# A change to a kernel

A Trainium2 kernel in raw Bass. Each change is traced through the code before it is run; then its result is given, and at the end why.

## The inputs

From the reference program:

~~~python
D_MODEL = 1024
BATCH = 1
SEQ = 256
DEPTH = 2
CHUNK = 64
Q_BLOCK = 128
RMS_EPS = 1e-6
FOX_HEADS = 4
FOX_HEAD_DIM = 64
DSA_HEADS = 4
DSA_HEAD_DIM = 64
DSA_KV_RANK = 128
IDX_HEADS = 8
IDX_HEAD_DIM = 32
IDX_TOPK = 256
RWKV_HEADS = 8
RWKV_HEAD_DIM = 64
RWKV_W_LORA = 64
RWKV_A_LORA = 64
RWKV_V_LORA = 32
RWKV_G_LORA = 128
RWKV_LN_EPS = 64e-5
FOX_W = FOX_HEADS * FOX_HEAD_DIM
DSA_W = DSA_HEADS * DSA_HEAD_DIM
RWKV_W = RWKV_HEADS * RWKV_HEAD_DIM
N_BRANCH = 3
GATE_W = N_BRANCH * D_MODEL
D_FF_DENSE = 2816
N_EXPERTS = 8
TOP_K_EXPERTS = 2
D_FF_EXPERT = 3584
FOX_COLS = (FOX_W, FOX_W, FOX_W, FOX_HEADS)
DSA_COLS = (DSA_W, DSA_KV_RANK, IDX_HEADS * IDX_HEAD_DIM, IDX_HEAD_DIM, IDX_HEADS)
RWKV_COLS = (RWKV_W, RWKV_W, RWKV_W, RWKV_W_LORA, RWKV_A_LORA, RWKV_G_LORA)
FOX_IN = sum(FOX_COLS)
DSA_IN = sum(DSA_COLS)
RWKV_IN = sum(RWKV_COLS)
D_IN = FOX_IN + DSA_IN + RWKV_IN + GATE_W
kernel_name = "hybrid_fox_dsa_rwkv7_moe_trunk"
~~~

The reference program's inputs, by name, type and shape:

~~~text
x: float32 [1, 256, 1024]
w_in: float32 [2, 1024, 6316]
b_gate: float32 [2, 3072]
g_mix: float32 [2, 1024]
fox_f_bias: float32 [2, 4]
dsa_kv_norm: float32 [2, 128]
dsa_w_uk: float32 [2, 4, 64, 128]
dsa_w_uv: float32 [2, 4, 128, 64]
rwkv_mu: float32 [2, 1792]
rwkv_w0: float32 [2, 512]
rwkv_w_up: float32 [2, 64, 512]
rwkv_a0: float32 [2, 512]
rwkv_a_up: float32 [2, 64, 512]
rwkv_g_up: float32 [2, 128, 512]
rwkv_k_k: float32 [2, 512]
rwkv_k_a: float32 [2, 512]
rwkv_r_k: float32 [2, 8, 64]
rwkv_ln_g: float32 [2, 512]
rwkv_ln_b: float32 [2, 512]
vres_down: float32 [1, 1024, 32]
vres_mu: float32 [1, 32]
vres_up: float32 [1, 32, 512]
vres_v0: float32 [1, 512]
p_fox: float32 [2, 256, 1024]
p_dsa: float32 [2, 256, 1024]
p_rwkv: float32 [2, 512, 1024]
w_out: float32 [2, 1024, 1024]
g_ffn: float32 [2, 1024]
ffn_w_gate: float32 [1, 1024, 2816]
ffn_w_up: float32 [1, 1024, 2816]
ffn_w_down: float32 [1, 2816, 1024]
router_w: float32 [1, 1024, 8]
router_b: float32 [1, 8]
moe_w_gate: float32 [1, 8, 1024, 3584]
moe_w_up: float32 [1, 8, 1024, 3584]
moe_w_down: float32 [1, 8, 3584, 1024]
g_final: float32 [1024]
~~~

## The kernel

This version passes the check below. Parts that the changes do not touch are left out, as marked.

~~~python
from contextlib import ExitStack
import concourse.bass as bass
from concourse import mybir
F32 = mybir.dt.float32
I32 = mybir.dt.int32
ALU = mybir.AluOpType
ACT = mybir.ActivationFunctionType
AX = mybir.AxisListType.X
P = 128
D = 1024
KD = D // P
T = 256
NT = T // P
DEPTH = 2
CHUNK = 64
EPS = 1e-6
FH, DH, RH, IH = 4, 4, 8, 8
HD = 64
TOPK = min(256, T // 4)
W_FOX = FH * HD
W_DSA = DH * HD
W_RW = RH * HD
KV = 128
FOX0 = 0
DSA0 = 3 * W_FOX + FH
RW0 = DSA0 + W_DSA + KV + IH * 32 + 32 + IH
GATE0 = RW0 + 3 * W_RW + 64 + 64 + 128
FF = 2816
NE = 8
FFE = 3584
NITEM = 16
LN_EPS = 64e-5
DECAY = 0.6065306597126334
NEG = -1e30
SLOT = KD * 512
CAP = 96
NG = CAP // 32
HALVES = ((0, 512), (2048, 384))
NLOAD = 24
def trunk(nc, a, out):
    ctx = ExitStack()
    with ctx:
        base = (nc.sbuf_base + 63) // 64 * 64
        end = nc.sbuf_usable_end
        cursor = [base]
        def place(name, shape, at=None, dt=F32):
            n = 4
            for s in shape[1:]:
                n *= s
            if at is None:
                at = cursor[0]
                cursor[0] = (at + n + 31) // 32 * 32
            assert at + n <= end, (name, at + n, end)
            return nc.alloc_sbuf_tensor_at(name, shape, dt, offset=at)
        def overlay(at, limit, items):
            made = {}
            for name, shape in items:
                n = 4
                for s in shape[1:]:
                    n *= s
                made[name] = place(name, shape, at)
                at += (n + 31) // 32 * 32
                assert at <= limit, (name, at, limit)
            return made
        ident = place("ident", [P, P])
        ones = place("ones", [P, P])
        blk = place("blk", [P, P])
# ... lines 68 to 73 left out
        pidx = place("pidx", [P, 1])
        cst = place("cst", [P, 8])
        rs = place("rs", [P, T])
        VA = place("VA", [P, P])
        VB = place("VB", [P, 64])
# ... lines 79 to 96 left out
        NS, NSE = 3, 8
# ... lines 98 to 157 left out
        E = overlay(moe0, end, [("ht", [P, NT, D]), ("xg", [P, KD, CAP]), ("Ys", [P, NG, 256]),
                                ("SpT", [P, NG, T]), ("Sl", [P, NT, CAP]), ("Sp", [P, NT, NG, 4, 32]),
                                ("lg", [P, NT, NE]), ("mr", [P, NT, NE]), ("sl", [P, NT, NE]),
                                ("eqr", [P, NT, NE]), ("csr", [P, NT, NE]), ("nr", [P, 4]),
# ... lines 162 to 170 left out
        F = overlay(lora0, lora1, [("gs", [P, NG, 512]), ("av", [P, NG, 512])])
        gs, av = F["gs"], F["av"]
        aT = place("aT", [P, NG, 4, P], sq0)
        banks = [ctx.enter_context(nc.psum_tensor(f"bank{i}", [P, 512], F32)) for i in range(8)]
        def sem(name):
            return ctx.enter_context(nc.semaphore(name))
        S = {n: sem(n) for n in (
# ... lines 178 to 191 left out
        def need(eng, name, value):
            assert value > 0
            eng.wait_ge(S[name], value)
        def stepper(eng, name):
            n = [0]
            def step(ins):
                ins.then_inc(S[name], 1)
                n[0] += 1
            def sync():
                if n[0]:
                    eng.wait_ge(S[name], n[0])
            return step, sync
# ... lines 204 to 206 left out
        def open_bank(pe, name):
            b = turn[0] % 8
            turn[0] += 1
            if fills[b]:
                pe.wait_ge(bank_done[b], fills[b])
            fills[b] += 1
            filling[name] = (b, fills[b])
            return banks[b]
        def close_bank(ins, name):
            ins.then_inc(bank_full[filling[name][0]], 1)
        def take(eng, name):
            b, n = filling[name]
            eng.wait_ge(bank_full[b], n)
            return banks[b]
        def done(ins, name):
            ins.then_inc(bank_done[filling[name][0]], 1)
        def need_sb(eng, name):
            b, n = filling[name]
            eng.wait_ge(bank_done[b], n)
# ... lines 226 to 228 left out
        def open_slot(pe, name):
            s = sturn[0] % NS
            sturn[0] += 1
            loads[s] += 1
            load_at[name] = (s, loads[s])
            pe.wait_ge(slot_full[s], 16 * loads[s])
            return slots[s]
        released = {}
        def free_slot(name, bank_name):
            b, n = filling[bank_name]
            released[name] = (bank_full[b], n)
        w_in = a["w_in"]
        def c3(t, k, n):
            return t[:, 0:k * n].rearrange("p (k n) -> p k n", k=k)
        def v2(bank):
            return bank[:, :].rearrange("p (m t) -> p m t", m=2)
        def v4(bank):
            return bank[:, :].rearrange("p (m t) -> p m t", m=4)
        block = ctx.enter_context(nc.Block())
        DOWN0 = FF // 512 + 1
        GI = 2
        DI = FF // 512
        loop_fill = {}
        @block.tensor
        def _(pe):
# ... lines 254 to 269 left out
            def norm(n):
                b = open_bank(pe, f"ss{n}")
                need(pe, "sq_ready", n + 1)
                for k in range(KD):
                    ins = mm(b[:, 0:T], ones[:, :], sq[:, k, :], start=k == 0, stop=k == KD - 1)
                close_bank(ins, f"ss{n}")
                need(pe, "h_ready", KD * (n + 1))
            def unit(o, w, c, n, rhs=h, nk=KD):
                for k in range(nk):
                    ins = mm(o, w[:, k, c:c + n], rhs[:, k, :], start=k == 0, stop=k == nk - 1)
                return ins
            def pair(name, w, c, wide=P):
                b = v2(open_bank(pe, name))
                unit(b[:, 0, :], w, c, P)
                ins = unit(b[:, 1, :], w, c + P, P)
                close_bank(ins, name)
                return ins
            def tokens(o, w, c, n):
                for tt in range(NT):
                    for k in range(KD):
                        ins = mm(o[:, tt, 0:n], h[:, k, tt * P:(tt + 1) * P], w[:, k, c:c + n],
                                 start=k == 0, stop=k == KD - 1)
                return ins
# ... lines 293 to 306 left out
            for l in range(DEPTH):
                L = f"{l}"
# ... lines 309 to 610 left out
                for nm, src, nk, ready in (("pf", oF, 2, 1), ("pd", oD, 2, 2), ("pr", yT, 4, 3)):
                    if nm == "pf":
# ... lines 613 to 615 left out
                        off = 0
                    elif nm == "pd":
                        need_sb(pe, L + "do")
                        off = 2
                    else:
                        w = c3(open_slot(pe, L + "pb"), 4, D)
                        need(pe, "o_ready", l + 1)
# ... lines 623 to 632 left out
                    if nm != "pf":
                        free_slot(L + ("pa" if nm == "pd" else "pb"), f"{l}{nm}3")
                need(pe, "merged", 4 * (l + 1))
                for s in range(2):
# ... lines 637 to 644 left out
                if l == 0:
# ... lines 646 to 650 left out
                    def dense(i, nf, first, last):
# ... lines 652 to 667 left out
                        for m in range(KD):
                            for k in range(nf):
                                ins = mm(v2(banks[4 + m // 2])[:, m % 2, :], w[:, k, m * P:(m + 1) * P],
                                         hid[:, k, :], start=first and k == 0, stop=last and k == nf - 1,
                                         skip_group_check=True)
                        ins.then_inc(S["down_done"], 1)
                    for bi in range(4, 8):
                        mm(banks[bi][:, :], cst[:, 0:1].broadcast_to([P, P]), cst[:, 0:1].broadcast_to([P, 512]),
                           start=True, stop=False, skip_group_check=True).then_inc(bank_full[bi], 1)
                    with pe.Fori(0, DI) as i:
# ... lines 678 to 687 left out
            br = b[:, 0:2 * NE].rearrange("p (t e) -> p t e", t=2)
            for tt in range(NT):
                for k in range(KD):
                    mm(br[:, tt, :], h[:, k, tt * P:(tt + 1) * P], w_rt[:, k, :], start=k == 0, stop=False)
                ins = mm(br[:, tt, :], ones[0:1, :], b_rt[:, :], start=False, stop=True)
            close_bank(ins, "rt")
            for tt in range(NT):
                for g in range(2):
                    n = f"ht{tt}{g}"
                    b = v4(open_bank(pe, n))
                    for j in range(4):
                        k = 4 * g + j
                        ins = nc.tensor.transpose(b[:, j, :], h[:, k, tt * P:(tt + 1) * P], ident[:, :])
                    close_bank(ins, n)
            need(pe, "route_c", 1)
# ... lines 703 to 707 left out
            close_bank(mm(b[:, 2 * NE:3 * NE], ones[:, :], sl[:, 1, :], start=False, stop=True), "cn")
            need(pe, "route_t", 1)
            b = open_bank(pe, "it")
            mm(b[:, 0:NITEM], ecol[:, 0:1].broadcast_to([P, P]), ident[:, 0:NITEM], start=True, stop=True)
            close_bank(mm(b[:, NITEM:2 * NITEM], ecol[:, 1:2].broadcast_to([P, P]), ident[:, 0:NITEM],
                          start=True, stop=True), "it")
            for i in range(4):
                need_sb(pe, f"ht{i // 2}{i % 2}")
            while turn[0] % 8:
                turn[0] += 1
            loop_fill["e"] = (list(fills), list(loads))
            for bi in range(8):
                pe.wait_ge(bank_done[bi], fills[bi])
            pe.wait_ge(S["tab_ready"], 2)
            items = pe.value_load(tab[0:1, NITEM:NITEM + 1], min_val=1, max_val=NITEM - 1)
            def gather():
                for half in range(2):
                    b = banks[half]
                    for j in range(4):
                        m = 4 * half + j
                        for tt in range(NT):
                            ins = mm(b[:, j * CAP:(j + 1) * CAP], ht[:, tt, m * P:(m + 1) * P], Sl[:, tt, :],
                                     start=tt == 0, stop=tt == NT - 1)
                    ins.then_inc(S["xg_full"], 1)
            pe.wait_ge(S["sel_item"], 1)
            gather()
            with pe.Fori(0, items) as i:
                def slot(n):
                    si, r = n % NSE, n // NSE
                    pe.wait_ge(slot_full[si], i * 48 + 16 * (loads[si] + r + 1))
                    return slots[si]
                def project(full, n0, width, b0, free):
                    for q in range(4):
                        w = c3(slot(n0 + q), 2, 4 * width)
                        for g in range(NG):
                            if q == 0 and free is not None:
                                free(g)
                            for kk in range(2):
                                k = 2 * q + kk
                                for p in range(4):
                                    ins = mm(banks[b0 + g][32 * p:32 * p + 32, 0:width], xg[:, k, 32 * g:32 * g + 32],
                                             w[:, kk, p * width:(p + 1) * width], start=k == 0, stop=k == KD - 1)
                            if q == 3 and g < NG - 1:
                                ins.then_inc(S[full], 1)
                        ins.then_inc(S["slots_used"], 1)
                def turned(half):
                    nb_ = HALVES[half][1] // P
                    for g in range(NG):
                        pe.wait_ge(S["av_done"], i * 6 + (3 + 3 * half + g + 1))
                        for b in range(nb_):
                            ins = nc.tensor.transpose(banks[3 + g][:, b * P:(b + 1) * P], av[:, g, b * P:(b + 1) * P],
                                                      ident[:, :])
                        ins.then_inc(S["t_full"], 1)
                def down(half, n0, q):
                    nb_ = HALVES[half][1] // P
                    w = c3(slot(n0 + q), nb_, D)
                    for g in range(NG):
                        if q == 0:
                            pe.wait_ge(S["aT_done"], i * 6 + (3 * half + g + 1))
                        o = banks[7][:, 0:256] if g == 2 else banks[6][:, 256 * g:256 * g + 256]
                        for b in range(nb_):
                            for p in range(4):
                                ins = mm(o[32 * p:32 * p + 32, :], aT[:, g, b, 32 * q:32 * q + 32],
                                         w[:, b, 256 * p:256 * p + 256],
                                         start=half == 0 and q == 0 and b == 0 and g != 1,
                                         stop=half == 1 and q == 3 and b == nb_ - 1, skip_group_check=True)
                        if half == 1 and q == 3 and g == 1:
                            ins.then_inc(S["d_full"], 1)
                    ins.then_inc(S["slots_used"], 1)
                def gate_bank(g):
                    if g == 0:
                        pe.wait_ge(S["xg_done"], i * 2 + 2)
                    elif g == 2:
                        pe.wait_ge(S["x_done"], i * 4 + 1)
                def up_bank(g):
                    pe.wait_ge(S["x_done"], i * 4 + (g + 2))
                def gate_bank_again(g):
                    pe.wait_ge(S["gs_done"], i * 6 + (g + 1))
                project("gate_full", 0, 512, 0, gate_bank)
                project("up_full", 4, 512, 3, up_bank)
                project("gate_full", 8, 384, 0, gate_bank_again)
                turned(0)
                for q in range(4):
                    down(0, 12, q)
                project("up_full", 16, 384, 3, None)
                turned(1)
                for q in range(4):
                    down(1, 20, q)
                    if q == 0:
                        pe.wait_ge(S["sel_item"], i + 2)
                        gather()
                        for g in range(NG):
                            o = banks[3][:, 0:256] if g == 2 else banks[2][:, 256 * g:256 * g + 256]
                            for tt in range(NT):
                                ins = nc.tensor.transpose(o[:, tt * P:(tt + 1) * P],
                                                          Sp[:, tt, g, :, :].rearrange("p r c -> p (r c)"), ident[:, :])
                            if g:
                                ins.then_inc(S["spt_full"], 1)
                pe.wait_ge(S["spt_done"], i * 2 + 2)
                pe.wait_ge(S["ys_act"], i + 1)
                pe.wait_ge(S["ys_dve"], i + 1)
                for j in range(2):
                    for g in range(NG):
                        for p in range(4):
                            ins = mm(v2(banks[2 + p])[:, j, :], Ys[32 * p:32 * p + 32, g, j * P:(j + 1) * P],
                                     SpT[32 * p:32 * p + 32, g, :], start=g == 0, stop=g == NG - 1)
                            if j == 1 and g == NG - 1:
                                ins.then_inc(S["s_full"], 1)
            n = 2 * DEPTH
            need(pe, "sq_ready", n + 1)
            for k in range(KD):
                ins = mm(banks[7][:, 0:T], ones[:, :], sq[:, k, :], start=k == 0, stop=k == KD - 1)
            ins.then_inc(S["y_item"], 1)
            need(pe, "h_ready", KD * (n + 1))
            for tt in range(NT):
                for g in range(2):
                    b = v4(banks[2 * tt + g])
                    for j in range(4):
                        k = 4 * g + j
                        ins = nc.tensor.transpose(b[:, j, :], h[:, k, tt * P:(tt + 1) * P], ident[:, :])
                    ins.then_inc(S["yscat"], 1)
        @block.sync
        def _(sp):
            def vec(tile, row, ap):
                n = ap.shape[0]
                sp.dma_start(rows[row:row + n, tile, :], ap).then_inc(S["rows_in"], 16)
            def lk(ap):
                return ap.rearrange("l (k p) -> (l k) p", p=P)
            sp.dma_start(xt[:, :, :], a["x"][0].rearrange("(t p) d -> p t d", p=P)).then_inc(S["x_in"], 16)
            vec(0, 0, lk(a["g_mix"]))
            vec(0, 16, lk(a["g_ffn"]))
            vec(0, 32, a["g_final"].rearrange("(k p) -> k p", p=P))
# ... lines 840 to 850 left out
            sp.dma_start(b_rt[:, :], a["router_b"]).then_inc(S["rows_in"], 16)
            def load(name, width, views):
                s, n = load_at[name]
                if (s, n - 1) in before:
                    sm, v = before[(s, n - 1)]
                    sp.wait_ge(sm, v)
                for i, (dst, src) in enumerate(views(slots[s])):
                    assert i == 0
                    sp.dma_start(dst, src).then_inc(slot_full[s], 16)
            before = {load_at[n]: released[n] for n in released}
            def columns(l, c0, n):
                src = w_in[l].rearrange("(k p) n -> p k n", p=P)[:, :, c0:c0 + n]
                return lambda t: [(c3(t, KD, n), src)]
# ... lines 864 to 878 left out
            for l in range(DEPTH):
                L = f"{l}"
# ... lines 881 to 908 left out
                def branch(parts):
                    def views(t):
                        return parts(t)
                    return views
# ... lines 913 to 954 left out
            md = a["moe_w_down"][0].rearrange("e (k p) n -> e p k n", p=P)
            def expert(e, free):
                n = 0
                for t_, half in ((mg, 0), (mu, 0), (mg, 1), (md, 0), (mu, 1), (md, 1)):
                    c0, width = HALVES[half]
                    nb_ = width // P
                    for q in range(4):
                        if t_ is md:
                            r0 = c0 // P + nb_ * q
                            src = t_[bass.ds(e, 1), :, r0:r0 + nb_, :]
                            dst = c3(slots[n % NSE], nb_, D)
                        else:
                            src = t_[bass.ds(e, 1), :, 2 * q:2 * q + 2, c0:c0 + 4 * width]
                            dst = c3(slots[n % NSE], 2, 4 * width)
                        free(n)
                        sp.dma_start(dst, src.rearrange("o p k n -> (o p) k n")).then_inc(slot_full[n % NSE], 16)
                        n += 1
            def first_free(n):
                if n >= NSE:
                    sp.wait_ge(S["slots_used"], n - NSE + 1)
# ... lines 975 to 977 left out
            with sp.Fori(0, rest) as i:
                e = sp.value_load(tab[0:1, bass.ds(i + 1, 1)], min_val=0, max_val=NE - 1)
                def free(n):
                    sp.wait_ge(S["slots_used"], i * NLOAD + (NLOAD + n - NSE + 1))
                expert(e, free)
            sp.wait_ge(S["out_tok"], 4)
            sp.dma_start(out[0].rearrange("(t p) d -> p t d", p=P), xt[:, :, :]).then_inc(S["stored"], 16)
            sp.wait_ge(S["stored"], 16)
        @block.gpsimd
        def _(gp):
            count, sync = stepper(gp, "pool_step")
            def step(ins):
                count(ins)
                sync()
            sel = nc.gpsimd.affine_select
            nc.gpsimd.memset(fbias[:, :], 0.0).then_inc(S["fb_zero"], 1)
            step(nc.gpsimd.memset(ident[:, :], 0.0))
            step(nc.gpsimd.memset(ones[:, :], 1.0))
            step(nc.gpsimd.memset(blk[:, :], 0.0))
            step(nc.gpsimd.memset(upper[:, :, :], 1.0))
            step(nc.gpsimd.memset(level[:, :, :], 0.0))
            step(nc.gpsimd.memset(fmask[:, :, :], 0.0))
            step(nc.gpsimd.memset(dmask[:, :, :], 0.0))
            step(nc.gpsimd.memset(cst[:, 0:1], 0.0))
            step(nc.gpsimd.memset(cst[:, 1:2], EPS))
            step(nc.gpsimd.memset(cst[:, 2:3], 1e-12))
            step(nc.gpsimd.memset(cst[:, 3:4], LN_EPS))
            step(nc.gpsimd.memset(cst[:, 4:5], 1.0))
            step(nc.gpsimd.iota(iota_i[:, :], pattern=[[1, P]], base=0, channel_multiplier=0))
            step(nc.gpsimd.iota(pidx_i[:, :], pattern=[[0, 1]], base=0, channel_multiplier=1))
            sync()
            step(nc.gpsimd.tensor_copy(iota[:, :], iota_i[:, :]))
            step(nc.gpsimd.tensor_copy(pidx[:, :], pidx_i[:, :]))
            step(nc.gpsimd.memset(blk[0:64, 0:64], 1.0))
            step(nc.gpsimd.memset(blk[64:128, 64:128], 1.0))
            step(nc.gpsimd.memset(dmask[0:64, 0, 64:128], NEG))
            step(nc.gpsimd.memset(dmask[0:64, 1, 192:256], NEG))
            for lv in range(7):
                bs = 1 << lv
                step(nc.gpsimd.memset(level[:, lv, :].rearrange("p (n b) -> p n b", b=2 * bs)[:, :, bs:], 1.0))
            step(sel(out=ident[:, :], in_=ident[:, :], compare_op=ALU.not_equal, fill=1.0, base=0,
                     pattern=[[-1, P]], channel_multiplier=1))
            for q in range(4):
                step(sel(out=upper[:, q, :], in_=upper[:, q, :], compare_op=ALU.is_ge if q % 2 else ALU.is_gt,
                         fill=0.0, base=0, pattern=[[1, P]], channel_multiplier=-1))
            for qt in range(NT):
# ... lines 1024 to 1038 left out
            sync()
            nc.gpsimd.memset(cst[:, 5:6], 0.0).then_inc(S["consts"], 1)
            for l in range(DEPTH):
                s_, n_ = load_at[f"{l}w1"]
                gp.wait_ge(slot_full[s_], 16 * n_)
                src = c3(slots[s_], KD, 260)[:, :, 256:260]
                if l:
                    need(gp, "merged", 4 * l)
                step(nc.gpsimd.memset(wf[:, :, :], 0.0))
                step(nc.gpsimd.tensor_copy(wf[:, :, 0:4], src))
                nc.gpsimd.tensor_copy(wf[:, :, 64:68], src).then_inc(S["f_w"], 1)
                s_, n_ = load_at[f"{l}w3"]
                gp.wait_ge(slot_full[s_], 16 * n_)
                src = c3(slots[s_], KD, 296)[:, :, 256:288]
                for q in range(4):
                    ins = nc.gpsimd.tensor_copy(wrep[:, :, 32 * q:32 * q + 32], src)
                    if q < 3:
                        step(ins)
                ins.then_inc(S["ik_w"], 1)
                need(gp, "ar_ready", l + 1)
                need_sb(gp, f"{l}vt1")
                need_sb(gp, f"{l}bo1")
                for lev in range(7):
                    for g in range(4):
                        if lev == 0:
                            for m in range(4 * g, 4 * g + 4):
                                need_sb(gp, f"{l}B{m}")
                        elif lev == 1:
                            need_sb(gp, f"{l}x0{g}")
                        else:
                            take(gp, f"{l}x{lev - 1}{g}")
                        nc.gpsimd.tensor_tensor(Lo[:, 4 * g:4 * g + 4, :], Bm[:, 4 * g:4 * g + 4, 0, :],
                                                level[:, lev:lev + 1, :].broadcast_to([P, 4, P]),
                                                ALU.mult).then_inc(S["lo_ready"], 1)
        @block.scalar
        def _(act):
            A = nc.scalar.activation
            step, sync = stepper(act, "scalar_step")
            need(act, "consts", 1)
            need(act, "smallw_in", 16 * 13)
            def copy(o, i, scale=1.0):
                return A(o, i, ACT.Copy, scale=scale)
            def evac(name, o, sel=lambda b: b[:, :], scale=1.0):
                b = take(act, name)
                done(copy(o, sel(b), scale), name)
            def norm_sq(n):
                need(act, "x_ready", n + 1)
                A(sq[:, :, :], x[:, :, :], ACT.Square, scale=1 / 32).then_inc(S["sq_ready"], 1)
            def norm_std(n):
                b = take(act, f"ss{n}")
                done(A(rs[:, :], b[:, 0:T], ACT.Sqrt, bias=cst[:, 1:2]), f"ss{n}")
            def exps(n, l):
                for part, buf in enumerate((L0, L1b)):
                    need(act, "max_ready", 2 * n + part + 1)
                    for hh in range(4):
                        A(buf[:, hh, :], buf[:, hh, :], ACT.Exp, bias=st[:, 2 * (n % 2) + part, 1, hh:hh + 1],
                          scale=0.125, accum_out=st[:, 2 * (n % 2) + part, 2, hh:hh + 1]
                          ).then_inc(S["exp_ready"], 1)
            for l in range(DEPTH):
                L = f"{l}"
# ... lines 1099 to 1116 left out
                need(act, "fox_e", l + 1)
                A(ft[:, :], ft[:, :], ACT.Ln, bias=cst[:, 4:5]).then_inc(S["fox_l"], 1)
                for i in range(8):
                    n = f"{l}rel{i // 4}{i % 4}"
# ... lines 1121 to 1125 left out
                b = take(act, L + "css")
                done(A(crin[:, :], b[:, 0:T], ACT.Sqrt, bias=cst[:, 1:2]), L + "css")
                evac(L + "ql0", ql[:, 0:4:2, :], v2)
                evac(L + "ql1", ql[:, 1:4:2, :], v2)
# ... lines 1130 to 1168 left out
                for g in range(2):
                    b = take(act, f"{l}ks{g}")
                    done(A(kstd[:, 2 * g:2 * g + 2, :], v2(b), ACT.Sqrt, bias=cst[:, 2:3]), f"{l}ks{g}")
                evac(f"{l}vt0", vt[:, 0, :])
                evac(f"{l}vt1", vt[:, 1, :])
# ... lines 1174 to 1193 left out
                for g in range(2):
                    b = take(act, f"{l}gv{g}")
                    done(A(ysq[:, 2 * g:2 * g + 2, :], v2(b), ACT.Sqrt, bias=cst[:, 3:4]), f"{l}gv{g}")
                fl, _, _ = loop_fill[f"g{l}"]
                with act.Fori(0, GI) as i:
# ... lines 1199 to 1210 left out
                    def silu(i, nf):
                        for g in range(nf // 2):
                            act.wait_ge(bank_full[g], i + (fl[g] + 1))
                            act.wait_ge(bank_done[2 + g], i + fl[2 + g])
                            A(hsig[:, 2 * g:2 * g + 2, :], v2(banks[g]), ACT.Silu).then_inc(bank_done[g], 1)
# ... lines 1216 to 1227 left out
            with act.Fori(0, items) as i:
                def silu(half):
                    width = HALVES[half][1]
                    for g in range(NG):
                        if g < NG - 1:
                            act.wait_ge(S["gate_full"], i * 4 + (2 * half + g + 1))
                        else:
                            act.wait_ge(S["slots_used"], i * NLOAD + (4, 12)[half])
                        act.wait_ge(S["av_done"], i * 6 + (3 * half + g + 1))
                        A(gs[:, g, 0:width], banks[g][:, 0:width], ACT.Silu).then_inc(S["gs_done"], 1)
                def turned(half):
                    width = HALVES[half][1]
                    for g in range(NG):
                        act.wait_ge(S["t_full"], i * 6 + (3 * half + g + 1))
                        A(aT[:, g, 0:width // P, :], banks[3 + g][:, 0:width].rearrange("p (b c) -> p b c", c=P),
                          ACT.Copy).then_inc(S["aT_done"], 1)
# ... lines 1244 to 1246 left out
                turned(1)
                act.wait_ge(S["spt_full"], i * 2 + 1)
                A(SpT[:, 0:2, :], v2(banks[2]), ACT.Copy).then_inc(S["spt_done"], 1)
                act.wait_ge(S["spt_full"], i * 2 + 2)
                A(SpT[:, 2, :], banks[3][:, 0:256], ACT.Copy).then_inc(S["spt_done"], 1)
                act.wait_ge(S["d_full"], i + 1)
                A(Ys[:, 0:2, :], v2(banks[6]), ACT.Copy).then_inc(S["ys_act"], 1)
            n = 2 * DEPTH
            need(act, "x_final", 1)
            A(sq[:, :, :], x[:, :, :], ACT.Square, scale=1 / 32).then_inc(S["sq_ready"], 1)
            need(act, "y_item", 1)
            A(rs[:, :], banks[7][:, 0:T], ACT.Sqrt, bias=cst[:, 1:2]).then_inc(S["fin_ready"], 1)
            for tt in range(NT):
                need(act, "yscat", 2 * tt + 1)
                A(xt[:, tt, 0:512], banks[2 * tt][:, :], ACT.Copy).then_inc(S["out_tok"], 1)
        @block.vector
        def _(dve):
            V = nc.vector
            tt_ = V.tensor_tensor
            step, sync = stepper(dve, "vector_step")
            def col(t, c):
                return t[:, c:c + 1]
# ... lines 1269 to 1280 left out
            need(dve, "smallw_in", 16 * 13)
            V.memset(cst[:, 6:7], 0.0).then_inc(S["x_ready"], 1)
            def norm(n, g0):
                need_sb(dve, f"ss{n}")
                step(V.reciprocal(rs[:, :], rs[:, :]))
                sync()
                for k in range(KD):
                    V.scalar_tensor_tensor(out=h[:, k, :], in0=x[:, k, :], scalar=col(VA, g0 + k), in1=rs[:, :],
                                           op0=ALU.mult, op1=ALU.mult).then_inc(S["h_ready"], 1)
            def scores(l, nm, n, mask):
                for part, (buf, nk) in enumerate(((L0, P), (L1b, T))):
# ... lines 1292 to 1300 left out
                    sync()
                    V.tensor_scalar(s_[:, 1, :], s_[:, 0, :], -0.125, None, ALU.mult).then_inc(S["max_ready"], 1)
                for part, (buf, nk) in enumerate(((L0, P), (L1b, T))):
                    s_ = st[:, 2 * (n % 2) + part]
# ... lines 1305 to 1309 left out
            for l in range(DEPTH):
                L = f"{l}"
# ... lines 1312 to 1322 left out
                step(V.tensor_scalar(nF8[:, :], F8[:, :], -8.0, None, ALU.mult))
                V.tensor_scalar(F8[:, :], F8[:, :], 8.0, None, ALU.mult).then_inc(S["fox_F"], 1)
                need_sb(dve, L + "iw")
                for i in range(8):
# ... lines 1327 to 1390 left out
                scores(l, "d", 2 * l + 1, wk)
                def shift(t0, t1, last=None):
                    step(tt_(mx[:, t0:t1, :], raw[:, t0:t1, 0:T], raw[:, t0:t1, 1:], ALU.subtract))
                    sync()
                    for t in range(t0, t1):
                        ins = V.scalar_tensor_tensor(out=mx[:, t, :], in0=mx[:, t, :], scalar=col(VA, 42 + 14 * l + t),
                                                     in1=raw[:, t, 1:], op0=ALU.mult, op1=ALU.add)
                        if last and t == t1 - 1:
                            ins.then_inc(S[last], 1)
                        else:
                            step(ins)
# ... lines 1402 to 1410 left out
                else:
                    V.memset(cst[:, 7:8], 0.0).then_inc(S["shift_ready"], 1)
                need_sb(dve, L + "v1")
                shift(4, 8)
# ... lines 1415 to 1421 left out
                if l == 0:
                    step(V.tensor_copy(vf[:, :, :], mx[:, 8:12, :]))
                    V.memset(cst[:, 7:8], 0.0).then_inc(S["v_ready"], 1)
                else:
                    need_sb(dve, L + "zv0")
# ... lines 1427 to 1469 left out
                def hc(t):
                    return t.rearrange("p j (c t) -> p j c t", c=2)
# ... lines 1472 to 1534 left out
                for i, nm in enumerate(("pf", "pd", "pr")):
# ... lines 1536 to 1543 left out
                    if i:
                        for g in range(4):
# ... lines 1546 to 1550 left out
                            if i == 1:
                                step(ins)
                            else:
                                ins.then_inc(S["merged"], 1)
                        if i == 1:
# ... lines 1556 to 1560 left out
                for g in range(4):
                    need_sb(dve, f"{l}xo{g}")
                V.memset(cst[:, 6:7], 0.0).then_inc(S["x_ready"], 1)
                norm(2 * l + 1, 16 + 8 * l)
                if l == 0:
                    fl, _, _ = loop_fill["d"]
                    def hidden(i, nf):
                        for g in range(nf // 2):
                            dve.wait_ge(bank_full[2 + g], i + (fl[2 + g] + 1))
                            dve.wait_ge(bank_done[g], i + (fl[g] + 1))
                            tt_(hid[:, 2 * g:2 * g + 2, :], hsig[:, 2 * g:2 * g + 2, :], v2(banks[2 + g]),
                                ALU.mult).then_inc(bank_done[2 + g], 1)
# ... lines 1573 to 1579 left out
                    for g in range(4):
                        dve.wait_ge(bank_done[4 + g], fl[4 + g] + 1)
                    V.memset(cst[:, 6:7], 0.0).then_inc(S["x_ready"], 1)
            b = take(dve, "rt")
            done(V.tensor_copy(lg[:, :, :], b[:, 0:2 * NE].rearrange("p (t e) -> p t e", t=2)), "rt")
# ... lines 1585 to 1587 left out
            sync()
            V.tensor_scalar(nr[:, 0:2], mr[:, :, 0], -1.0, None, ALU.mult).then_inc(S["route"], 1)
            for t in range(NT):
                step(V.tensor_scalar(sl[:, t, :], lg[:, t, :], mr[:, t, 1:2], None, ALU.is_gt))
                step(V.tensor_scalar(eqr[:, t, :], lg[:, t, :], mr[:, t, 1:2], None, ALU.is_equal))
            sync()
            step(V.tensor_reduce(out=nr[:, 2:4], in_=sl[:, :, :], op=ALU.add, axis=AX))
# ... lines 1595 to 1615 left out
            step(tt_(pos[:, :, :], pv, sl[:, :, :], ALU.mult))
            step(V.tensor_scalar(nb[:, 0, :], b[:, 2 * NE:3 * NE], 0.5, None, ALU.is_gt))
            step(V.tensor_scalar(cmp[:, :], b[:, 2 * NE:3 * NE], 2 * CAP + 0.5, None, ALU.is_gt))
            done(V.tensor_scalar(nb[:, 1, :], b[:, 2 * NE:3 * NE], CAP + 0.5, None, ALU.is_gt), "cn")
            need_sb(dve, "cn")
            sync()
            step(V.tensor_scalar(pos[:, :, :], pos[:, :, :], 1.0, None, ALU.subtract))
            step(tt_(nb[:, 0, :], nb[:, 0, :], nb[:, 1, :], ALU.add))
            sync()
            step(tt_(nb[:, 0, :], nb[:, 0, :], cmp[:, :], ALU.add))
            sync()
            step(V.tensor_scalar(nb[:, 0, 0:1], nb[:, 0, 0:1], 1.0, None, ALU.max))
            sync()
            step(V.tensor_tensor_scan(cb[:, :], nb[:, 0, :], nb[:, 0, :], 0.0, ALU.add, ALU.max))
            sync()
            step(V.tensor_scalar(cmp[:, :], cb[:, :], pidx[:, 0:1], None, ALU.is_le))
            step(V.tensor_scalar(more[:, :], cb[0:1, NE - 1:NE], 1.0, None, ALU.subtract))
            step(V.tensor_copy(tab[0:1, NITEM:NITEM + 1], cb[0:1, NE - 1:NE]))
            sync()
# ... lines 1635 to 1641 left out
            sync()
            V.tensor_scalar(ecol[:, 1:2], ecol[:, 1:2], float(CAP), None, ALU.mult).then_inc(S["route_t"], 1)
            b = take(dve, "it")
            done(V.tensor_copy(ebc[:, :, :], b[:, 0:2 * NITEM].rearrange("p (a i) -> p a i", a=2)), "it")
            need_sb(dve, "it")
            V.tensor_copy(tab[0:1, 0:NITEM], ebc[0:1, 0, :]).then_inc(S["tab_ready"], 1)
            step(tt_(oh[:, :, :], ebc[:, 0, :].unsqueeze(2).broadcast_to([P, NITEM, NE]),
                     iota[:, 0:NE].unsqueeze(1).broadcast_to([P, NITEM, NE]), ALU.is_equal))
            sync()
            for src, dst in ((pos, posI), (gt, gateI)):
                for t in range(NT):
                    step(tt_(pr[:, :, :], oh[:, :, :], src[:, t, :].unsqueeze(1).broadcast_to([P, NITEM, NE]), ALU.mult))
                    sync()
                    step(V.tensor_reduce(out=dst[:, t, :], in_=pr[:, :, :], op=ALU.add, axis=AX))
                    sync()
            for t in range(NT):
                step(tt_(posI[:, t, :], posI[:, t, :], ebc[:, 1, :], ALU.subtract))
            sync()
            dve.wait_ge(S["tab_ready"], 2)
            items = dve.value_load(tab[0:1, NITEM:NITEM + 1], min_val=1, max_val=NITEM - 1)
            def pick(i):
                for t in range(NT):
                    ins = V.tensor_scalar(Sl[:, t, :], iota[:, 0:CAP], posI[:, t, bass.ds(i, 1)], None, ALU.is_equal)
                return ins
            V.memset(cst[:, 6:7], 0.0).then_inc(S["av_done"], 3)
            V.memset(cst[:, 7:8], 0.0).then_inc(S["x_done"], 4)
            pick(0).then_inc(S["sel_item"], 1)
            for half in range(2):
                dve.wait_ge(S["xg_full"], half + 1)
                V.tensor_copy(xg[:, 4 * half:4 * half + 4, :],
                              banks[half][:, 0:4 * CAP].rearrange("p (k c) -> p k c", c=CAP)).then_inc(S["xg_done"], 1)
            slots4 = iota[:, 0:CAP].rearrange("p (g c) -> p g c", c=32).unsqueeze(2).broadcast_to([P, NG, 4, 32])
            with dve.Fori(0, items) as i:
                def act_up(half):
                    width = HALVES[half][1]
                    for g in range(NG):
                        if g < NG - 1:
                            dve.wait_ge(S["up_full"], i * 4 + (2 * half + g + 1))
                        else:
                            dve.wait_ge(S["slots_used"], i * NLOAD + (8, 20)[half])
                        dve.wait_ge(S["gs_done"], i * 6 + (3 * half + g + 1))
                        tt_(av[:, g, 0:width], gs[:, g, 0:width], banks[3 + g][:, 0:width],
                            ALU.mult).then_inc(S["av_done"], 1)
                pick(i + 1)
                for t in range(NT):
                    ins = V.tensor_scalar(Sp[:, t, :, :, :], slots4, posI[:, t, bass.ds(i, 1)],
                                          gateI[:, t, bass.ds(i, 1)], ALU.is_equal, ALU.mult)
                ins.then_inc(S["sel_item"], 1)
                act_up(0)
                act_up(1)
                for half in range(2):
                    dve.wait_ge(S["xg_full"], i * 2 + (half + 3))
                    V.tensor_copy(xg[:, 4 * half:4 * half + 4, :],
                                  banks[half][:, 0:4 * CAP].rearrange("p (k c) -> p k c", c=CAP)).then_inc(S["xg_done"], 1)
                dve.wait_ge(S["slots_used"], i * NLOAD + NLOAD)
                V.tensor_copy(Ys[:, 2, :], banks[7][:, 0:256]).then_inc(S["ys_dve"], 1)
                for p in range(4):
                    dve.wait_ge(S["s_full"], i * 4 + (p + 1))
                    o = x[:, 2 * p:2 * p + 2, :]
                    tt_(o, o, v2(banks[2 + p]), ALU.add).then_inc(S["x_done"], 1)
            dve.wait_ge(S["x_done"], items * 4 + 4)
            V.memset(cst[:, 6:7], 0.0).then_inc(S["x_final"], 1)
            need(dve, "fin_ready", 1)
            step(V.reciprocal(rs[:, :], rs[:, :]))
            sync()
            for k in range(KD):
                V.scalar_tensor_tensor(out=h[:, k, :], in0=x[:, k, :], scalar=col(VA, 32 + k), in1=rs[:, :],
                                       op0=ALU.mult, op1=ALU.mult).then_inc(S["h_ready"], 1)
            for t in range(NT):
                need(dve, "yscat", 2 * t + 2)
                V.tensor_copy(xt[:, t, 512:1024], banks[2 * t + 1][:, :]).then_inc(S["out_tok"], 1)
_INS = ["x", "w_in", "b_gate", "g_mix", "fox_f_bias", "dsa_kv_norm", "dsa_w_uk", "dsa_w_uv", "rwkv_mu",
        "rwkv_w0", "rwkv_w_up", "rwkv_a0", "rwkv_a_up", "rwkv_g_up", "rwkv_k_k", "rwkv_k_a", "rwkv_r_k",
        "rwkv_ln_g", "rwkv_ln_b", "vres_down", "vres_mu", "vres_up", "vres_v0", "p_fox", "p_dsa",
        "p_rwkv", "w_out", "g_ffn", "ffn_w_gate", "ffn_w_up", "ffn_w_down", "router_w", "router_b",
        "moe_w_gate", "moe_w_up", "moe_w_down", "g_final"]
def kernel(**inputs):
    import numpy as _np
    import concourse.bacc as _bacc
    from concourse import mybir as _mybir
    from concourse.bass_utils import run_bass_kernel_spmd as _run
    nc = _bacc.Bacc("TRN2", target_bir_lowering=False, num_devices=1)
    arrays, aps = {}, {}
    for name in _INS:
        v = _np.ascontiguousarray(inputs[name])
        arrays[f"in_{name}"] = v
        aps[name] = nc.dram_tensor(f"in_{name}", v.shape, _mybir.dt.from_np(v.dtype), kind="ExternalInput").ap()
    o = nc.dram_tensor("out_0", (1, T, D), F32, kind="ExternalOutput").ap()
# ... lines 1730 to 1733 left out
~~~

## The check

Each version is built for the chip and then run in the instruction-level simulator with its race detector on. The run must end, and the outputs must be finite and agree with the reference within bounds. A version can fail by a data race, a semaphore race, a deadlock, NaN or inf, wrong values, a read of memory that it has not written, or a refusal by the build. The simulator fills memory that was never written with NaN and refuses most reads of bytes that still belong to an earlier tile.

## Change 1, to the kernel above

~~~diff
--- before.py
+++ after.py
@@ -37,6 +37,7 @@
 NG = CAP // 32
 HALVES = ((0, 512), (2048, 384))
 NLOAD = 24
+SCAT = (3, 4, 5, 7)
 def trunk(nc, a, out):
     ctx = ExitStack()
     with ctx:
@@ -729,6 +730,14 @@
                             ins = mm(b[:, j * CAP:(j + 1) * CAP], ht[:, tt, m * P:(m + 1) * P], Sl[:, tt, :],
                                      start=tt == 0, stop=tt == NT - 1)
                     ins.then_inc(S["xg_full"], 1)
+            def scatter():
+                for j in range(2):
+                    for g in range(NG):
+                        for p in range(4):
+                            ins = mm(v2(banks[SCAT[p]])[:, j, :], Ys[32 * p:32 * p + 32, g, j * P:(j + 1) * P],
+                                     SpT[32 * p:32 * p + 32, g, :], start=g == 0, stop=g == NG - 1)
+                            if j == 1 and g == NG - 1:
+                                ins.then_inc(S["s_full"], 1)
             pe.wait_ge(S["sel_item"], 1)
             gather()
             with pe.Fori(0, items) as i:
@@ -736,8 +745,16 @@
                     si, r = n % NSE, n // NSE
                     pe.wait_ge(slot_full[si], i * 48 + 16 * (loads[si] + r + 1))
                     return slots[si]
-                def project(full, n0, width, b0, free):
+                def scatter_add():
+                    pe.wait_ge(S["spt_done"], i * 2 + 2)
+                    pe.wait_ge(S["ys_act"], i + 1)
+                    pe.wait_ge(S["ys_dve"], i + 1)
+                    scatter()
+                def project(full, n0, width, b0, free, between=None):
                     for q in range(4):
+                        if q == 2 and between is not None:
+                            pe.wait_ge(S["xg_done"], i * 2 + 2)
+                            between()
                         w = c3(slot(n0 + q), 2, 4 * width)
                         for g in range(NG):
                             if q == 0 and free is not None:
@@ -764,6 +781,8 @@
                     for g in range(NG):
                         if q == 0:
                             pe.wait_ge(S["aT_done"], i * 6 + (3 * half + g + 1))
+                            if half == 0 and g == 2:
+                                pe.wait_ge(S["x_done"], i * 4 + 4)
                         o = banks[7][:, 0:256] if g == 2 else banks[6][:, 256 * g:256 * g + 256]
                         for b in range(nb_):
                             for p in range(4):
@@ -776,14 +795,14 @@
                     ins.then_inc(S["slots_used"], 1)
                 def gate_bank(g):
                     if g == 0:
-                        pe.wait_ge(S["xg_done"], i * 2 + 2)
+                        pe.wait_ge(S["xg_done"], i * 2 + 1)
                     elif g == 2:
-                        pe.wait_ge(S["x_done"], i * 4 + 1)
+                        pe.wait_ge(S["spt_done"], i * 2 + 1)
                 def up_bank(g):
-                    pe.wait_ge(S["x_done"], i * 4 + (g + 2))
+                    pe.wait_ge(S["x_done"], i * 4 + (g + 1))
                 def gate_bank_again(g):
                     pe.wait_ge(S["gs_done"], i * 6 + (g + 1))
-                project("gate_full", 0, 512, 0, gate_bank)
+                project("gate_full", 0, 512, 0, gate_bank, scatter_add)
                 project("up_full", 4, 512, 3, up_bank)
                 project("gate_full", 8, 384, 0, gate_bank_again)
                 turned(0)
@@ -793,26 +812,19 @@
                 turned(1)
                 for q in range(4):
                     down(1, 20, q)
-                    if q == 0:
-                        pe.wait_ge(S["sel_item"], i + 2)
-                        gather()
-                        for g in range(NG):
-                            o = banks[3][:, 0:256] if g == 2 else banks[2][:, 256 * g:256 * g + 256]
-                            for tt in range(NT):
-                                ins = nc.tensor.transpose(o[:, tt * P:(tt + 1) * P],
-                                                          Sp[:, tt, g, :, :].rearrange("p r c -> p (r c)"), ident[:, :])
-                            if g:
-                                ins.then_inc(S["spt_full"], 1)
-                pe.wait_ge(S["spt_done"], i * 2 + 2)
-                pe.wait_ge(S["ys_act"], i + 1)
-                pe.wait_ge(S["ys_dve"], i + 1)
-                for j in range(2):
-                    for g in range(NG):
-                        for p in range(4):
-                            ins = mm(v2(banks[2 + p])[:, j, :], Ys[32 * p:32 * p + 32, g, j * P:(j + 1) * P],
-                                     SpT[32 * p:32 * p + 32, g, :], start=g == 0, stop=g == NG - 1)
-                            if j == 1 and g == NG - 1:
-                                ins.then_inc(S["s_full"], 1)
+                for g in range(NG):
+                    o = banks[3][:, 0:256] if g == 2 else banks[2][:, 256 * g:256 * g + 256]
+                    for tt in range(NT):
+                        ins = nc.tensor.transpose(o[:, tt * P:(tt + 1) * P],
+                                                  Sp[:, tt, g, :, :].rearrange("p r c -> p (r c)"), ident[:, :])
+                    if g:
+                        ins.then_inc(S["spt_full"], 1)
+                pe.wait_ge(S["sel_item"], i + 2)
+                gather()
+            pe.wait_ge(S["spt_done"], items * 2 + 2)
+            pe.wait_ge(S["ys_act"], items + 1)
+            pe.wait_ge(S["ys_dve"], items + 1)
+            scatter()
             n = 2 * DEPTH
             need(pe, "sq_ready", n + 1)
             for k in range(KD):
@@ -1070,6 +1082,10 @@
                         nc.gpsimd.tensor_tensor(Lo[:, 4 * g:4 * g + 4, :], Bm[:, 4 * g:4 * g + 4, 0, :],
                                                 level[:, lev:lev + 1, :].broadcast_to([P, 4, P]),
                                                 ALU.mult).then_inc(S["lo_ready"], 1)
+            need(gp, "x_ready", 4)
+            nc.gpsimd.memset(Ys[:, :, :], 0.0).then_inc(S["ys_act"], 1)
+            nc.gpsimd.memset(SpT[:, :, :], 0.0).then_inc(S["spt_done"], 2)
+            nc.gpsimd.memset(cst[:, 0:1], 0.0).then_inc(S["ys_dve"], 1)
         @block.scalar
         def _(act):
             A = nc.scalar.activation
@@ -1664,13 +1680,17 @@
                     ins = V.tensor_scalar(Sl[:, t, :], iota[:, 0:CAP], posI[:, t, bass.ds(i, 1)], None, ALU.is_equal)
                 return ins
             V.memset(cst[:, 6:7], 0.0).then_inc(S["av_done"], 3)
-            V.memset(cst[:, 7:8], 0.0).then_inc(S["x_done"], 4)
             pick(0).then_inc(S["sel_item"], 1)
             for half in range(2):
                 dve.wait_ge(S["xg_full"], half + 1)
                 V.tensor_copy(xg[:, 4 * half:4 * half + 4, :],
                               banks[half][:, 0:4 * CAP].rearrange("p (k c) -> p k c", c=CAP)).then_inc(S["xg_done"], 1)
             slots4 = iota[:, 0:CAP].rearrange("p (g c) -> p g c", c=32).unsqueeze(2).broadcast_to([P, NG, 4, 32])
+            def add_item(i):
+                for p in range(4):
+                    dve.wait_ge(S["s_full"], i * 4 + (p + 1))
+                    o = x[:, 2 * p:2 * p + 2, :]
+                    tt_(o, o, v2(banks[SCAT[p]]), ALU.add).then_inc(S["x_done"], 1)
             with dve.Fori(0, items) as i:
                 def act_up(half):
                     width = HALVES[half][1]
@@ -1682,6 +1702,7 @@
                         dve.wait_ge(S["gs_done"], i * 6 + (3 * half + g + 1))
                         tt_(av[:, g, 0:width], gs[:, g, 0:width], banks[3 + g][:, 0:width],
                             ALU.mult).then_inc(S["av_done"], 1)
+                add_item(i)
                 pick(i + 1)
                 for t in range(NT):
                     ins = V.tensor_scalar(Sp[:, t, :, :, :], slots4, posI[:, t, bass.ds(i, 1)],
@@ -1695,10 +1716,7 @@
                                   banks[half][:, 0:4 * CAP].rearrange("p (k c) -> p k c", c=CAP)).then_inc(S["xg_done"], 1)
                 dve.wait_ge(S["slots_used"], i * NLOAD + NLOAD)
                 V.tensor_copy(Ys[:, 2, :], banks[7][:, 0:256]).then_inc(S["ys_dve"], 1)
-                for p in range(4):
-                    dve.wait_ge(S["s_full"], i * 4 + (p + 1))
-                    o = x[:, 2 * p:2 * p + 2, :]
-                    tt_(o, o, v2(banks[2 + p]), ALU.add).then_inc(S["x_done"], 1)
+            add_item(items)
             dve.wait_ge(S["x_done"], items * 4 + 4)
             V.memset(cst[:, 6:7], 0.0).then_inc(S["x_final"], 1)
             need(dve, "fin_ready", 1)
~~~

### Trace

1. Hunks in order.
   - `SCAT = (3, 4, 5, 7)` names the scatter banks, formerly 2 to 5.
   - `scatter()` holds the old scatter matmuls: it reads Ys and SpT, writes banks[SCAT[p]] and increments s_full.
   - `scatter_add()` waits on spt_done, ys_act and ys_dve. `project` gains `between`, called at q == 2 after `xg_done >= i*2+2`.
   - `down` gains `x_done >= i*4+4` at half 0, q 0, g 2 (bank 7).
   - `gate_bank`: g 0 waits on xg_done i*2+1 instead of i*2+2; g 2 waits on spt_done i*2+1 instead of x_done. `up_bank` waits on x_done i*4+(g+1).
   - The end of the trip now has the Sp transposes, then the sel_item wait, then the gather; a last scatter follows the loop.
   - Pool zeroes Ys, SpT and cst column 0 after x_ready 4, with increments 1, 2 and 1.
   - DVE loses the 4-increment x_done memset. `add_item(i)` opens the trip, and `add_item(items)` follows the loop.

2. Pool seeds. `need(gp, "x_ready", 4)` is met by the DVE memset after layer 1's `need_sb(dve, f"{l}xo{g}")`. The counts run 1 (start), 2 (layer 0 before its FFN), 3 (after the dense FFN) and 4. Which mixer buffers lie under Ys and SpT is left out, so no finding rests on that. The seeds give ys_act 1, spt_done 2 and ys_dve 1. Each is attached to its own memset, so Pool's eight cores need no order among the three. `cst[:, 0:1]` gets the value it already held, and its printed PE reads belong to layer 0.

3. Can two engines' increments on one semaphore be confused? ACT's first ys_act increment follows `d_full >= 1`. That comes from PE after the trip 0 scatter, which waited for Pool's value 1. ACT's spt_done increments follow spt_full, also after that scatter. DVE's ys_dve follows slots_used 24. Pool's increments therefore precede all of them, and no wait can be met by the wrong one.

4. Scatter counts. In trip 0, PE passes spt_done 2, ys_act 1 and ys_dve 1 and produces s_full 1..4. DVE's `add_item(0)` waits for 1..4 and adds zeros from the seeded tiles. Trip 3 needs spt_done 8 (2 + 3*2), ys_act 4 and ys_dve 4, all reached by the end of trip 2. After the loop the need is spt_done 2*items+2 and ys_act items+1, which match. x_done ends at 4*(items+1), equal to the final wait.

5. Banks 3, 4, 5 and 7. DVE reads them as p = 0..3. The up projection waits on x_done i*4+1, +2 and +3 for banks 3, 4 and 5, which are the right counts. Bank 7 is next written by down g 2, behind i*4+4. Before the next scatter, bank 3's SpT copy is covered by spt_done i*2+2 and bank 7's Ys copy by ys_dve. Banks 4 and 5 were read by ACT before aT_done, which `down(1, 20, 0)` waited for.

6. Bank 2 in gate g 2. It last held transposes g 0 and 1, which ACT reads with its first spt_done increment of trip i-1. That makes 2 + 2(i-1) + 1 = 2i+1, exactly the new wait. In trip 0 the seeded 2 passes, and nothing in the loop has used bank 2. This closes.

7. Banks 0 and 1 in gate g 0 and g 1. The gather does `b = banks[half]` and increments xg_full once per half. DVE copies `banks[half][:, 0:4 * CAP]` and increments xg_done once per half, so banks[0] is free at 2i+1 and banks[1] only at 2i+2. The old g 0 wait on 2i+2 covered both banks. Now g 0 waits on 2i+1, which suffices for bank 0 and for xg k = 0..3, read by q 0 and q 1. What covers g 1? `gate_bank` has branches for 0 and 2 only, so `free(1)` emits nothing. At q 0, g 1, PE writes `banks[0 + 1][32p:32p+32, 0:512]` with start at k == 0.

8. Trip 0 by hand. PE finishes gather half 0 (xg_full 1) and half 1 (xg_full 2), enters the loop, waits for slot 0's load and for xg_done 1, and issues eight g 0 matmuls into bank 0. It then writes bank 1. DVE after xg_done 1 waits for xg_full 2 and reads bank 1, columns 0..383. Its increment to 2 is awaited by PE only at q == 2, after bank 1 has been overwritten at q 0 and q 1. Another edge? `slot_full` comes from SP, whose first eight loads need no consumption and whose later ones follow PE's slots_used. Neither passes through this DVE copy.

9. A middle trip, i = 3: DVE raises xg_done to 7 after banks[0] and 8 after banks[1]. PE needs 7 for g 0, none for g 1, spt_done 7 (from ACT) for g 2, and 8 only at q 2. The pair stays unordered. The g 0 matmuls may take longer than a 384-column copy, but elapsed time is not an edge. The Trainium skill's PSUM page says engines meeting in one bank and quadrant collide in hardware and that PSUM must be guarded by semaphore per bank. Here bank 1 has neither a guard nor an ordering path.

10. Moved transposes. They read Sp before `sel_item >= i+2`. PE has by then waited in `turned(1)` for av_done from act_up, which DVE issues after the Sp writes. The Trainium skill's VectorE page has the next op held until the pipe empties, and its TensorE page calls the DVE queue strict FIFO, so a later DVE op's increment follows these writes. That page warns about dependent reads on the same engine without a semaphore; this consumer is PE, behind a completion semaphore. The gather's Sl read stays behind sel_item.

11. Reuse and progress. DVE rewrites Sl and Sp only after `add_item(i)` saw s_full, issued after PE's earlier reads of both. Ys and SpT are rewritten after the scatter in PE order, behind d_full, spt_full or slots_used. Trip 0's `add_item` needs the q 2 scatter, which needs only xg_done 2, already given before DVE enters its loop, so no cycle forms. The scatter uses the same row slices as before, and each p has its own bank, apart from the open gate groups in 0, 1 and 2.

12. Weighing. Progress, counts and the other banks hold. One fault stands on every trip: the DVE copy out of banks[1] and PE's gate g 1 write into banks[1] have no semaphore between them. It first arises at trip 0's gate projection. Stale or overwritten xg values would be only a consequence, so the race detector should speak first, with a data race on PSUM bank 1.

Verdict before the run: it fails with a data race (chance of passing: 4 in 100).

### Result

The version failed with a data race.

~~~text
PsumBankConflict: PSUM bank conflict (core 0): DVE READ(bank1) and the earlier PE WRITE(bank1) both use PSUM bank 1, partitions 0-31, and nothing orders them: the earlier instruction is PE instruction #2866 and engine DVE is only synchronized with PE instructions through #2857.
Prior Instruction I-3314 :  PE Matmult out=[dt.float32@bank1_set:[[512, 32], [1, 512]]] in=[dt.float32@slot0_77_set:[[4096, 128], [1, 512]], dt.float32@xg_159_set+32:[[768, 128], [1, 32]]] start_tensor_calc=True stop_tensor_calc=False tile_size=(128, 32) tile_position=(0, 0) 
Current Instruction I-7183 : DVE TensorCopy wait:S[xg_full]>=2 out=[dt.float32@xg_159_set+384:[[768, 128], [1, 384]]] in=[dt.float32@bank1_set:[[512, 128], [1, 384]]]  update:S[xg_done]++1
~~~

## Trying a fix

Steps 7 and 8 found this fault. I-3314, PE #2866, is gate g 1 opening bank 1; I-7183 is the DVE copy at `xg_full` 2, synchronized with PE only through #2857. `free(1)` must wait for `xg_done` i*2+2; g 0 may keep its earlier count.

~~~diff
--- before.py
+++ after.py
@@ -797,4 +797,6 @@
                     if g == 0:
                         pe.wait_ge(S["xg_done"], i * 2 + 1)
+                    elif g == 1:
+                        pe.wait_ge(S["xg_done"], i * 2 + 2)
                     elif g == 2:
                         pe.wait_ge(S["spt_done"], i * 2 + 1)
~~~

The second `xg_done` increment of each gather comes from the copy out of bank 1, so the new wait puts every gate g 1 write after that read. DVE gives it before `add_item(i)`, which waits on the scatter at q 2, so no cycle forms. The printed counts for the scatter banks close. The remaining risk is a second fault behind the first, likely in the bytes that the Pool seeds of `Ys` and `SpT` overwrite. Chance of passing: 88 in 100.

The patched version passed the check.

The pass confirms that bank 1's copy now precedes the gate g 1 write; the patched version was not run on a chip. The patch cures the fault. It gives up only the unsafe overlap of g 1 with that copy, while g 0 keeps its earlier start. The wait for `i * 2 + 2` at q == 2 is now redundant, though no run without it is shown. The forecast's worry about bytes under `Ys` and `SpT` rested on left-out lines, and no fault there showed.

## Why change 1 failed

The rule is the Trainium skill's PSUM rule, which the check enforces: two engines in one bank and quadrant need a semaphore between them. Before the change, the g 0 wait for `i * 2 + 2` stood ahead of all gate writes in PE order, so it covered bank 1 as well. A chip can be harmed too: a collision raises an error and corrupts reads, and a late copy would read gate sums. Whether they overlap depends on timing.

The trace in hindsight. Steps 7 and 8 decided it, and both hold. Step 10 overstates the VectorE page of the Trainium skill: that page says that a next op that is not held starts earlier, and that the DRAIN is not a data-visibility fence, so the order of the Sp writes before the later increment is not shown for the chip by that page. Step 11 is too narrow where it says that the q 2 scatter of trip 0 needs only `xg_done` 2: `scatter_add` also waits for the counts that Pool seeds on `spt_done`, `ys_act` and `ys_dve`, as step 4 has it. Those do not depend on `add_item`, so its finding that no cycle forms stands. The patched version keeps the seeds, the counts, banks 3, 4, 5 and 7, the bank 2 wait and the early transposes of steps 2 to 6, 10 and 11, so the simulator accepts those together. Step 2 left open what lies under Ys and SpT, and step 8's account of SP's loads rests partly on left-out lines.

To carry over. When a wait that guarded several PSUM banks is lowered to an earlier count, list which bank each count frees and check that the first write into each remaining bank is still ordered after the other engine's last access to it, by a wait of its own or by one that stands earlier on the writing engine.
